# A change to a kernel

A Trainium2 kernel in raw Bass. Each change is traced through the code before it is run; then its result is given, and at the end why.

## The inputs

From the reference program:

~~~python
D_MODEL = 1024
BATCH = 1
SEQ = 512
DEPTH = 1
DEC_BATCH = 8
DEC_SEQ = 4
PAST_LEN = 4096
PAGE_SIZE = 128
N_BRANCH = 4
BRANCH_W = D_MODEL // N_BRANCH
GDN_H = 4
GDN_DK = 64
GDN_DV = BRANCH_W // GDN_H
HG_H = 4
HG_DK = 64
HG_DV = BRANCH_W // HG_H
SSD_H = 8
SSD_P = BRANCH_W // SSD_H
SSD_N = 64
SSD_G = 2
ML_H = 4
ML_DK = 64
ML_DV = BRANCH_W // ML_H
CONV_K = 4
CHUNK = 64
D_FF = -(-8 * D_MODEL // (3 * 256)) * 256
EPS = 1e-6
NEG = -1e30
GDN_CONV_W = 2 * GDN_H * GDN_DK + GDN_H * GDN_DV
SSD_CONV_W = SSD_H * SSD_P + 2 * SSD_G * SSD_N
IN_SPLITS = (GDN_CONV_W, GDN_H * GDN_DV, GDN_H, GDN_H,
             HG_H * HG_DK, HG_H * HG_DK, HG_H * HG_DV, HG_H * HG_DV,
             SSD_H * SSD_P, SSD_CONV_W, SSD_H,
             ML_H * ML_DK, ML_H * ML_DK, ML_H * ML_DV, ML_H * ML_DV, ML_H, ML_H,
             N_BRANCH * D_MODEL)
kernel_name = 'hybrid_gdn_hgrn2_ssd_mlstm_step'
~~~

The reference program's inputs, by name, type and shape:

~~~text
x_prompt: float32 [1, 512, 1024]
x_sample: float32 [8, 4, 1024]
c_prompt: float32 [1, 1024]
c_sample: float32 [8, 1024]
state_gdn: float32 [1, 8, 4, 64, 64]
state_gdn_conv: float32 [1, 8, 3, 768]
state_hgrn: float32 [1, 8, 4, 64, 64]
state_ssd: float32 [1, 8, 8, 64, 32]
state_ssd_conv: float32 [1, 8, 3, 512]
state_mlstm_c: float32 [1, 8, 4, 64, 64]
state_mlstm_n: float32 [1, 8, 4, 64]
state_mlstm_m: float32 [1, 8, 4]
ada_w: float32 [1, 1024, 6144]
ada_b: float32 [1, 6144]
norm1_w: float32 [1, 1024]
norm2_w: float32 [1, 1024]
w_in: float32 [1, 1024, 7960]
gdn_conv_w: float32 [1, 4, 768]
gdn_conv_b: float32 [1, 768]
gdn_a_log: float32 [1, 4]
gdn_dt_bias: float32 [1, 4]
gdn_norm_w: float32 [1, 64]
hg_lb_logits: float32 [1, 256]
hg_norm_w: float32 [1, 64]
ssd_conv_w: float32 [1, 4, 512]
ssd_conv_b: float32 [1, 512]
ssd_a_log: float32 [1, 8]
ssd_dt_bias: float32 [1, 8]
ssd_d: float32 [1, 8]
ssd_norm_w: float32 [1, 256]
ml_b_i: float32 [1, 4]
ml_b_f: float32 [1, 4]
ml_norm_w: float32 [1, 64]
w_branch: float32 [1, 4, 256, 1024]
w_out: float32 [1, 1024, 1024]
ffn_w_in: float32 [1, 1024, 5632]
ffn_w_out: float32 [1, 2816, 1024]
final_norm_w: float32 [1024]
~~~

## The kernel

This version passes the check below. Parts that the changes do not touch are left out, as marked.

~~~python
from contextlib import ExitStack
import numpy as np
import concourse.bass as bass
from concourse import mybir
F32 = mybir.dt.float32
F32R = mybir.dt.float32r
U32 = mybir.dt.uint32
ALU = mybir.AluOpType
ACT = mybir.ActivationFunctionType
AX = mybir.AxisListType
P = 128
D = 1024
# ... lines 13 to 20 left out
NT = T // P
# ... lines 22 to 59 left out
def host_constants():
# ... lines 61 to 66 left out
    for n, s in enumerate(LEVELS):
# ... lines 68 to 80 left out
class Chain:
    def __init__(self, sem, stages):
        self.sem, self.stages = sem, stages
        self.at = {(t, name): n for n, (t, name, _) in enumerate(stages)}
# ... lines 85 to 88 left out
    def after(self, eng, t, name):
        eng.wait_ge(self.sem, self.at[(t, name)] + 1)
# ... lines 91 to 152 left out
PAIRS = [0, NT, 2]
# ... lines 154 to 164 left out
RESULT, GROUPS, BANK_FREE, _used = {}, 0, {}, {}
for _u, (_kind, _v) in enumerate(SEQUENCE):
    for _part in {"mix": (2, 3), "ada": (1,), "turn": (0,)}[_kind]:
        _bank = _part % 2 if _kind == "mix" else 0 if _kind == "ada" else 1
        BANK_FREE[(_u, _bank)] = _used.get(_bank, 0)
        _used[_bank] = GROUPS + 1
        RESULT[(_u, _part)] = GROUPS
        GROUPS += 1
ADA_READ = {v: RESULT[(u, 1)] + 1 for u, (kind, v) in enumerate(SEQUENCE) if kind == "ada"}
TILE_DONE = [RESULT[(u, 3)] + 1 for u, (kind, v) in enumerate(SEQUENCE) if kind == "mix"]
# ... lines 175 to 198 left out
SAMPLE_COSTS = {"g_tokens": 0.9, "g_scale": 1.3, "g_bcast": 0.4, "g_diff": 0.7, "g_decay": 0.34, "g_kk": 0.5, "g_lower": 1.0,
# ... lines 200 to 206 left out
                "m_state": 2.0, "m_statec": 2.7, "m_norm": 0.4, "m_normc": 0.5}
def cost(name, engine, t=0):
# ... lines 209 to 213 left out
    return COST[engine]
def shared_order(chains):
    free = {"pe": 0.0, "dve": 0.0, "act": 0.0}
    at = {c: 0 for c in chains}
# ... lines 218 to 220 left out
    mix_tiles = [u for u, (kind, _) in enumerate(SEQUENCE) if kind == "mix"]
    split, stage_ = 1, 0
    for e in range(2):
        when[("lo", 0, e)] = when[("half", -1, e)] = 0.0
    left = {c: sum(cost(name, eng, t) + 0.1 for t, name, eng in stages) for c, stages in chains.items()}
    while unit < UNITS or any(at[c] < len(chains[c]) for c in chains):
        best = None
        for c in chains:
# ... lines 229 to 236 left out
            if best is None or rank < best_rank - 1e-9:
                best, best_rank = (start, c, t, name, eng), rank
        if evac:
            start = max(free["act"], evac[0][0])
            if best is None or start <= best[0]:
                best = (start, "x", evac[0][1], "read", "act")
        late, freed = when.get(("s", NT, "s_statec")), when.get(("x", ADA_READ[6]))
        late = max(late, freed + LOADED) if late is not None and freed is not None else None
        if split < (EARLY if late is None else len(mix_tiles)):
            e, side = stage_ // 2, stage_ % 2
            need = ("hi", split, e) if side else ("half", split - (1 if split == len(mix_tiles) - 1 else 2), e)
            if need in when:
                eng = "dve" if side else "act"
                start = max(free[eng], when[need], late if split >= EARLY else 0.0)
                if best is None or start <= best[0]:
                    best = (start, "x", split, ("lo" if side else "hi") + str(e), eng)
        if unit < UNITS:
# ... lines 254 to 258 left out
            if kind == "mix":
                needs.append(("lo", v, part_ // 2))
            behind = kind == "mix" and v >= EARLY
            filler = unit >= EARLY
            known = all(n in when for n in needs) and not (behind and late is None)
# ... lines 264 to 271 left out
            if known and (best is None or start < best[0]):
                best = (start, "x", unit, f"part{part_}", "pe")
        start, c, t, name, eng = best
        if c == "x" and name == "read":
# ... lines 276 to 278 left out
        elif c == "x" and eng != "pe":
# ... lines 280 to 284 left out
        elif c == "x":
# ... lines 286 to 301 left out
    while evac:
        out.append(("x", evac.pop(0)[1], "read", "act"))
    return out
def trunk(nc, A, O):
    ctx = ExitStack()
    with ctx:
# ... lines 308 to 312 left out
        ps = ctx.enter_context(nc.psum_tensor("ps", [P, 8, 512], F32))
# ... lines 314 to 335 left out
        twice = [("ring", [P, R, SLOT]),
# ... lines 337 to 339 left out
                 ("high", [P, KD, TA]),
# ... lines 341 to 343 left out
        guards = [nc.sbuf_tensor(name, shape, F32) for name, shape in twice]
        ring, hT, pj, scr, _, kg, MTr, Rr = (g.__enter__() for g in guards)
# ... lines 346 to 397 left out
        def piece(m):
            if m < M_GATE:
                n, e = first["z"] + m // 2, m % 2
                return n, ring[:, n % R, :].rearrange("p (k c) -> p k c", k=KD)[:, :, e * P:(e + 1) * P]
            if m < M_WOUT:
                n, e = first["gate"] + (m - M_GATE) // 2, m % 2
                return n, ring[:, n % R, :].rearrange("p (k e c) -> p k e c", k=KD, e=2)[:, :, e, :]
            if m < M_FFA:
                n, e = first["wout"] + (m - M_WOUT) // 2, m % 2
                return n, ring[:, n % R, :].rearrange("p (k c) -> p k c", k=KD)[:, :, e * P:(e + 1) * P]
            if m < M_FFB:
                n, e = first["ffa"] + (m - M_FFA) // 2, m % 2
                return n, ring[:, n % R, :].rearrange("p (k e c) -> p k e c", k=KD, e=2)[:, :, e, :]
            n = first["ffb"] + m - M_FFB
            return n, ring[:, n % R, 0:PIECE].rearrange("p (k c) -> p k c", c=P)
        def parts(m):
            if m < M_WOUT:
                return (b[m % 2][:, 0:KD * P].rearrange("p (k c) -> p k c", c=P) for b in (w_hi, w_lo))
            if m < M_FFB:
                at = W0 + WD * ((0, 3)[m % 2] if m < M_FFA else (0, 5, 3)[(m - M_FFA) % 3])
                where = ((at, KD * P), (at + WD, KD * P))
            else:
                where = (((W0 + 4 * WD, PIECE), (W0 + 4 * WD + PIECE, PIECE)), ((W0, PIECE), (W0 + PIECE, PIECE)))[m % 2]
            return (scr_parts[:, at:at + n].rearrange("p (k c) -> p k c", c=P) for at, n in where)
# ... lines 422 to 426 left out
        def raw_unit(s, parts=False):
            n = first["ffa"] + CL + s
            return n, (ring_parts if parts else ring)[:, n % R, :].rearrange("p (k e c) -> p k e c", k=KD, e=2)
# ... lines 430 to 462 left out
        w_split_hi, w_split = sem("w_split_hi"), sem("w_split")
# ... lines 464 to 481 left out
        x_done, x_read = sem("x_done"), sem("x_read")
# ... lines 483 to 492 left out
        gdn = Chain(gdn_s, [s for t in (PRE, *PAIRS) for s in gdn_stages(t)])
        hgrn = Chain(hgrn_s, [s for t in (PRE, *PAIRS) for s in hgrn_stages(t)])
        rest = Chain(rest_s, [s for t in (PRE, *tiles) for s in ssd_stages(t)] + [s for t in tiles for s in mlstm_stages(t)])
        order = shared_order({"g": gdn.stages, "h": hgrn.stages, "s": rest.stages})
# ... lines 497 to 508 left out
        for u, (kind, v) in enumerate(SEQUENCE):
# ... lines 510 to 528 left out
        def _(sp):
# ... lines 530 to 536 left out
            def load(kind, slot, idx):
                full = ring[:, slot, :]
                if kind in ("ada1", "ada2", "mixer", "z", "wout"):
                    src = kp({"ada1": "ada_w", "ada2": "ada_w", "mixer": "w_in", "z": "w_in", "wout": "w_out"}[kind])
# ... lines 541 to 545 left out
                    for h in range(2):
                        sp.dma_start(dst[:, 4 * h:4 * h + 4, :], src[:, 4 * h:4 * h + 4, bass.ds(c0, 256)]).then_inc(w_in_slot[slot], 16)
                elif kind == "gate":
# ... lines 549 to 552 left out
                elif kind == "ffa":
# ... lines 554 to 561 left out
            def vectors():
# ... lines 563 to 570 left out
                for n, name in enumerate(("gdn_norm_w", "hg_norm_w", "ml_norm_w")):
# ... lines 572 to 603 left out
            def store(dst, src):
                sp.dma_start(dst, src).then_inc(stored, 16)
# ... lines 606 to 614 left out
            for n in range(R + 2, len(loads)):
# ... lines 616 to 622 left out
                if n == SSD_OUT:
                    rest.after(sp, NT, "s_statec")
# ... lines 625 to 630 left out
                if n == GDN_OUT:
                    gdn.after(sp, NT, "g_statec")
                    qheads(O[10][0], Q_g, "gdn")
                if n == HGRN_OUT:
                    hgrn.after(sp, NT, "h_statec")
                    qheads(O[12][0], Q_h, "hgrn")
                if n == 7:
                    pre.after(sp, 0, "xc")
                    sp.dma_start(x_out, part(0, KD * TA)).then_inc(d_xout, 16)
                    sp.dma_start(s_hist[0:3 * NB, :], A["state_ssd_conv"][0].rearrange("b k c -> (b k) c")).then_inc(d_hist, 16)
                    pre.after(sp, 0, "norm1")
# ... lines 642 to 660 left out
            for idx in range(counts["gate"]):
                if idx < 2:
                    sp.wait_ge(x_done, TILE_DONE[EARLY + 2 * idx + 1])
                else:
                    sp.wait_ge(w_split, 2 * idx - 2)
                load("gate", slot_of("gate", idx), idx)
                if idx == 1:
                    hgrn.after(sp, PAIRS[-1], "h_outc1")
                    lift_weights(0)
                    rest.after(sp, NT, "m_normc")
                    lift_weights(1)
                    qheads(O[15][0], Q_c, "mlstm")
                if idx in (2, 3, 4):
                    out, S = ((4, S_h), (2, S_g), (7, S_c))[idx - 2]
                    if idx == 3:
                        gdn.after(sp, PAIRS[-1], "g_outc11")
# ... lines 677 to 688 left out
            for idx in range(R):
                sp.wait_ge(w_split, M_GATE + 2 * (counts["gate"] - R + idx) + 2)
# ... lines 691 to 693 left out
            for idx in range(R):
                sp.wait_ge(w_split, M_WOUT + 2 * idx + 2)
                load("ffa", slot_of("ffa", idx), idx)
            for idx in range(R, counts["ffa"]):
                if idx - R < CL:
                    sp.wait_ge(w_split, M_FFA + 2 * (idx - R) + 2)
# ... lines 700 to 705 left out
            with sp.Fori(0, 3) as i:
                for r in range(R):
                    sp.wait_ge(w_split, i * R + (M_FFB + r + 1))
# ... lines 709 to 721 left out
        def _(pool):
# ... lines 723 to 731 left out
            for chain, name, tl, po, so, d in ((gdn, "g_tailc", g_tail, O[3], O[11], d_tail_g), (rest, "s_tailc", s_tail, O[6], O[14], d_tail_s)):
                chain.after(pool, PRE, name)
# ... lines 734 to 738 left out
        def _(pe):
# ... lines 740 to 773 left out
            pre.after(pe, 0, "ctc")
# ... lines 775 to 804 left out
            def three(out, wh, wl, hi, lo, start, stop):
                mm(out, wh, hi, start, False)
                mm(out, wl, hi, False, False)
                return mm(out, wh, lo, False, stop)
            def unit_part(u, part_):
                kind, v = SEQUENCE[u]
                bank = part_ % 2 if kind == "mix" else 0 if kind == "ada" else 1
                if (part_ < 2 if kind == "mix" else part_ == 0) and BANK_FREE[(u, bank)]:
                    pe.wait_ge(x_read, BANK_FREE[(u, bank)])
                if kind == "mix":
# ... lines 815 to 817 left out
                    wh, (_, wl) = mix_hi(v, e), mix_weights(v, e)
# ... lines 819 to 825 left out
                elif kind == "ada":
# ... lines 827 to 829 left out
                else:
                    pe.wait_ge(x_read, ADA_READ[v])
# ... lines 832 to 845 left out
            def tails(feats, hist, bank):
                for n in range(len(feats)):
                    tr(ps[:, bank + 1, 256 + n * 24:256 + (n + 1) * 24], hist[0:3 * NB, n * P:(n + 1) * P])
                for n, f in enumerate(feats):
# ... lines 850 to 942 left out
            def gdn_pe():
                gdn.begin(pe, PRE, "g_tail")
                pe.wait_ge(x_read, units_through(GV + 1))
# ... lines 946 to 955 left out
                for t in PAIRS:
# ... lines 957 to 965 left out
                    if t == 0:
                        rest.after(pe, PRE, "s_rcolc2")
# ... lines 968 to 990 left out
                    for side, queries in enumerate((kb, pj[:, GQ:GQ + 2, c])):
# ... lines 992 to 1157 left out
            def hgrn_pe():
# ... lines 1159 to 1164 left out
                for t in PAIRS:
# ... lines 1166 to 1202 left out
                    for n, S in enumerate((S_h, S_h1, S_h2, S_h3)):
# ... lines 1204 to 1210 left out
            def rest_pe():
# ... lines 1212 to 1219 left out
                for n in range(3):
                    rest.begin(pe, PRE, f"s_rcol{n}")
                    for t in range(2 * n, min(2 * n + 2, NT + 1)):
                        c0, w = t * P, (P if t < NT else NS)
                        for m, src in enumerate((RS(scr), RK(scr), Vr, RN(scr))):
                            last = tr(ps[0:w, 2 + t % 2, m * NR:(m + 1) * NR], src[0:NR, c0:c0 + w])
# ... lines 1226 to 1228 left out
                pe.wait_ge(x_read, units_through(SC))
# ... lines 1230 to 1232 left out
                for t in range(NT + 1):
# ... lines 1234 to 1260 left out
                    if t < NT:
# ... lines 1262 to 1277 left out
                        for b, S in enumerate((S_s, S_s1)):
# ... lines 1279 to 1306 left out
                for t in range(NT + 1):
# ... lines 1308 to 1312 left out
                    if t == 0:
                        pe.wait_ge(x_read, units_through(MV + 1))
# ... lines 1315 to 1331 left out
                    block_scores(t, 2, pj[:, MK:MK + 2, c], pj[:, MQ:MQ + 2, c]).then_inc(rest_s, 1)
                    yield
                    if t < NT:
                        rest.begin(pe, t, "m_out0")
                        chunk_outputs(2, bV, bD, bKd, True).then_inc(rest_s, 1)
                        yield
                        rest.begin(pe, t, "m_out1")
                        state_outputs(2, (S_c, S_cn1[:, 0]), f(bQ))
                        state_outputs(2, (S_n, S_cn1[:, 1]), f(bQ), P).then_inc(rest_s, 1)
                        yield
                    else:
                        rest.begin(pe, t, "m_out")
                        pe.wait_ge(d_q["mlstm"], 128)
                        vals = lambda h: bV[0:w, h * DK:(h + 1) * DK]
                        on = lambda h: ones[0:w, 0:DK]
                        outputs(t, 2, vals, v(bD), S_c, Q_c, f(bQ), 0)
                        outputs(t, 2, on, v(bD), S_n, Q_n[:, :, :].unsqueeze(3).to_broadcast([P, 2, NB, DK]), f(bQ), 256).then_inc(rest_s, 1)
                        yield
                    rest.begin(pe, t, "m_den")
                    for p in range(2):
                        last = bcast2(ps[:, 2, p * w:(p + 1) * w], R_M + 2 * p, 1, Vr[0:NR, c])
                    last.then_inc(rest_s, 1)
                    yield
                    if t == NT:
                        rest.begin(pe, t, "m_state")
                        q_increments(bKd, b_Ue, 2).then_inc(rest_s, 1)
                        yield
                        rest.begin(pe, t, "m_norm")
                        for h in range(4):
                            last = mm(ps[half(h % 2), 2, h // 2 * NB:(h // 2 + 1) * NB], bKd[0:NS, h * DK:(h + 1) * DK],
                                      cst[0:NS, K_OWN:K_OWN + NB])
                        last.then_inc(rest_s, 1)
                        yield
            gens = {"g": gdn_pe(), "h": hgrn_pe(), "s": rest_pe()}
            for chain, t, name, engine in order:
                if engine == "pe" and chain == "x":
                    unit_part(t, int(name[-1]))
                elif engine == "pe":
                    next(gens[chain])
            def product(m, bank, hi, lo, start=True, stop=True, at=None, tiles_split=None, tiles=act_split):
                pe.wait_ge(w_split, (m if at is None else at) + 1)
                wh, wl = parts(m)
                n = len(hi)
                for k in range(n):
                    if tiles_split is not None:
                        pe.wait_ge(tiles, tiles_split + k + 1)
                    for h in range(2):
                        c = slice(h * HN, (h + 1) * HN)
                        o = ps[:, bank + h, 0:HN]
                        mm(o, wh[:, k, :], hi[k][:, c], start and k == 0, False)
                        mm(o, wl[:, k, :], hi[k][:, c], False, False)
# ... lines 1383 to 1388 stand in the diff
                        pe.wait_ge(gate_read, k - 1)
                    product(k, 2 * (k % 2), *h_parts)
                if 2 <= k < 6:
                    n = k - 2
                    mid.begin(pe, 0, f"o_ss{n}")
                    for f in range(2):
                        for h in range(2):
                            last = mm(ps[:, 4 + 2 * f + h, 0:HN], ones if n == 2 else b64, rms[n][f][:, h * HN:(h + 1) * HN])
                    last.then_inc(mid_s, 1)
                if k >= M_GATE + LAG:
                    j = k - M_GATE - LAG
                    d, n = j // 4, j % 4
                    if j < 4:
                        pe.wait_ge(branch_ready, j + 1)
                    if n == 0:
                        pe.wait_ge(d_wb[d % 2], 16 * (d // 2 + 1))
                    if j >= 2:
                        pe.wait_ge(lin_read, j - 1)
                    for h in range(2):
                        for kk in range(2):
                            last = mm(ps[:, 4 + 2 * (j % 2) + h, 0:HN], wb_slot[d % 2][:, 2 * n + kk, :],
                                      pj[:, BR[2 * n + kk], h * HN:(h + 1) * HN], kk == 0, kk == 1)
                    last.then_inc(lin_done, 1)
            pe.drain().then_inc(mid_s, 1)
            for j in range(KD):
                if j >= 2:
                    pe.wait_ge(tile_read, tiles_before["wout"] + j - 1)
                product(M_WOUT + j, 2 * (j % 2), m_hi, m_lo, tiles_split=0 if j == 0 else None)
            mid.begin(pe, 0, "ss2")
            for n in range(2):
                sum_squares(n)
            pe.drain().then_inc(mid_s, 1)
            pe.wait_ge(act_split, KD + 1)
            def ffa(idx, par):
                later = not isinstance(idx, int) or idx >= 2
                if later:
                    pe.wait_ge(tile_read, idx + (tiles_before["ffa"] - 1))
                product(M_FFA + 2 * idx, 2 * par, *h_parts)
                if later:
                    pe.wait_ge(lin_read, idx + (4 * KD - 1))
                product(M_FFA + 2 * idx + 1, 4 + 2 * par, *h_parts)
            pe.wait_ge(w_split, M_FFA + 2)
            for k in range(KD):
                pe.wait_ge(act_split, KD + 2 + k)
                for e in range(2):
                    wh, wl = parts(M_FFA + e)
                    for h in range(2):
                        c = slice(h * HN, (h + 1) * HN)
                        last = three(ps[:, 4 * e + h, 0:HN], wh[:, k, :], wl[:, k, :], h_hi[:, k, c], h_lo[:, k, c], k == 0, k == KD - 1)
                    if k == KD - 1:
# ... lines 1439 to 1446 left out
            def unit(s):
                b0, b1, b2, b3 = sw_banks(s)
                _, low_ = raw_unit(s, True)
# ... lines 1450 to 1503 left out
            mid.after(pe, 0, "colc3")
# ... lines 1505 to 1509 left out
        def _(act):
# ... lines 1511 to 1525 left out
            def rsqrt(chain, name, dst, src, scale):
                chain.begin(act, 0, name)
                act.wait_ge(zeroed, 2)
                act.activation(dst, src, ACT.Ln, scale=scale, bias=colp[:, 3:4])
                act.drain()
                act.activation(dst, dst, ACT.Exp, scale=-0.5)
                act.drain().then_inc(chain.sem, 1)
            two = lambda b: b.rearrange("p (h n) -> p h n", h=2)
            def weights_high(i, e):
                raw, _ = mix_weights(i, e)
                n = load_of[("mixer", i // 2)]
                landed(act, n % R, n)
                user = i - 1 if i == last_tile else i - 2
                if user >= 0 and e == 0:
                    act.wait_ge(x_half, user + 1)
                elif user >= 0:
                    act.wait_ge(x_done, TILE_DONE[user])
                act.activation(mix_hi(i, e), raw, ACT.Copy).then_inc(x_split_hi, 1)
            act.wait_ge(x_summed, 1)
            rsqrt(pre, "rs1", two(rstd[:, :]), ps[:, 4:6, 0:HN], 1.0 / D)
            for e in range(2):
                weights_high(0, e)
# ... lines 1548 to 1558 left out
            def read_group(g):
                act.wait_ge(x_done, g + 1)
                u, part_ = READ_OF[g]
                kind, v = SEQUENCE[u]
                if kind == "mix":
                    f, h = 2 * MIX_ORDER[v // 2] + v % 2, part_ % 2
                    if f == SZ:
                        act.wait_ge(q_out["ssd"], 128)
                    act.activation(pj[:, f, h * HN:(h + 1) * HN], ps[:, h, 0:HN], ACT.Copy).then_inc(x_read, 1)
                elif kind == "ada":
                    act.activation(rstd[:, 0:512], ps[:, 0, :], ACT.Copy).then_inc(x_read, 1)
                else:
                    c0 = 16 + 4 * v
                    act.activation(mod[:, c0:c0 + 4, :].rearrange("p c b -> p (c b)"), ps[:, 1, 0:36], ACT.Copy).then_inc(x_read, 1)
            def gdn_act():
                for n, f in enumerate(CONV_G):
                    gdn.begin(act, PRE, f"g_silu{n}")
                    act.activation(pj[:, f, :], g_acc[:, 544 * (n % 2):544 * (n % 2 + 1)], ACT.Silu).then_inc(gdn_s, 1)
                    yield
                for n in range(4):
                    gdn.begin(act, PRE, f"g_l2r{n}")
                    x = part(2176 + 544 * n, TA)
                    act.activation(two(x), ps[:, 4:6, 0:HN], ACT.Ln, bias=colp[:, 3:4])
                    act.drain()
                    act.activation(x, x, ACT.Exp, scale=-0.5).then_inc(gdn_s, 1)
                    yield
                for t in PAIRS:
                    w, n4 = (P, 512) if t < NT else (NS, 4 * NS)
                    gdn.begin(act, t, "g_decay")
                    act.activation(gD[0:w, 0:n4], gD[0:w, 0:n4], ACT.Exp).then_inc(gdn_s, 1)
                    yield
                    gdn.begin(act, t, "g_t1")
                    act.activation(gT[0:w, 0:n4], ps[0:w, 4, 0:n4], ACT.Copy).then_inc(gdn_s, 1)
                    yield
                    for n in levels_of(t)[1:]:
                        gdn.begin(act, t, f"g_xc{n}")
                        act.activation(gX[0:w, 0:n4], ps[0:w, 4, 0:n4], ACT.Copy).then_inc(gdn_s, 1)
                        yield
                    gdn.begin(act, t, "g_skc")
                    if t < NT:
                        act.activation(g_w[:, 0:256], ps[:, 4, P:P + 256], ACT.Copy)
                        act.activation(g_sk.rearrange("k (j b x) -> k b j x", j=2, b=2),
                                       ps[:, 4:6, :].rearrange("k b (a x) -> k b a x", x=P)[:, :, 0:4:3, :], ACT.Copy)
                        act.drain().then_inc(gdn_s, 1)
                    else:
                        act.activation(g_sk[:, 0:2 * w], ps[:, 4, 0:2 * w], ACT.Copy).then_inc(gdn_s, 1)
                    yield
            def hgrn_act():
                hgrn.begin(act, PRE, "h_lb1")
                act.activation(hrow[0:1, 0:256], hrow[0:1, 0:256], ACT.Exp).then_inc(hgrn_s, 1)
                yield
                hgrn.begin(act, PRE, "h_lb5")
                act.activation(hcol[:, :, 3:5], hcol[:, :, 3:5], ACT.Ln).then_inc(hgrn_s, 1)
                yield
                hgrn.begin(act, PRE, "h_silu")
                act.wait_ge(x_read, units_through(HI + 1))
                rest.after(act, PRE, "s_w")
                for m in range(2):
                    act.activation(kg[:, m, :], pj[:, HF + m, :], ACT.Sigmoid, scale=-1.0)
                for m in range(2):
                    act.activation(pj[:, HQ + m, :], pj[:, HQ + m, :], ACT.Silu)
                act.drain().then_inc(hgrn_s, 1)
                yield
                a_, b_ = part(C0, TA), part(C0 + 544, TA)
                for f in range(2):
                    for name, x, src in ((f"h_ls{f}", a_, pj[:, HF + f, :]), (f"h_ln{f}", b_, b_)):
                        hgrn.begin(act, PRE, name)
                        act.activation(x, src, ACT.Abs)
                        act.drain()
                        act.activation(x, x, ACT.Exp, scale=-1.0)
                        act.drain()
                        act.activation(x, x, ACT.Ln, bias=1.0).then_inc(hgrn_s, 1)
                        yield
                for t in PAIRS:
                    w = 2 * P if t < NT else NS
                    for n in levels_of(t):
                        hgrn.begin(act, t, f"h_dec{n}")
                        act.activation(hEf[:, 0:2 * w], hEf[:, 0:2 * w], ACT.Exp).then_inc(hgrn_s, 1)
                        yield
                    hgrn.begin(act, t, "h_dec")
                    act.activation(hQ[:, 0:2 * w].rearrange("k (p l) -> k p l", p=2), pj[:, HF:HF + 2, t * P:t * P + w], ACT.Exp)
                    act.activation(hEf[:, 0:2 * w], hEf[:, 0:2 * w], ACT.Exp)
                    act.drain().then_inc(hgrn_s, 1)
                    yield
            def rest_act():
                rest.begin(act, PRE, "s_whi")
                act.wait_ge(d_wsm, 80)
                act.activation(wsm_hi, wsm, ACT.Copy).then_inc(rest_s, 1)
                yield
                rest.begin(act, PRE, "s_rb")
                act.wait_ge(d_row, 96)
                z, e, ln = (rowbuf(scr, n) for n in range(3))
                act.activation(two(Vr[0:32, :]), ps[R_I:P, 2:4, 0:HN], ACT.Sigmoid)
                act.activation(e, z, ACT.Abs)
                act.activation(colp[0:NR, 1:2], colp[0:NR, 1:2], ACT.Exp)
                act.drain()
                act.activation(e, e, ACT.Exp, scale=-1.0)
                act.drain()
                act.activation(ln, e, ACT.Ln, bias=1.0)
                act.drain().then_inc(rest_s, 1)
                yield
                rest.begin(act, PRE, "s_rexp")
                act.activation(Er[0:NR, :], Er[0:NR, :], ACT.Exp)
                act.activation(RK(scr), RK(scr), ACT.Exp)
                act.activation(Vr[R_M:NR, :], MTr[R_M:NR, :], ACT.Exp, scale=-1.0)
                act.drain().then_inc(rest_s, 1)
                yield
                for n, f in enumerate(CONV_S):
                    rest.begin(act, PRE, f"s_silu{n}")
                    act.activation(pj[:, f, :], s_acc[:, 544 * (n % 2):544 * (n % 2 + 1)], ACT.Silu).then_inc(rest_s, 1)
                    yield
                for name, n in (("s_decay", 8), ("m_decay", 4)):
                    for t in range(NT + 1):
                        w, l = (P, DK) if t < NT else (NS, NS)
# ... lines 1673 to 1686 stand in the diff
                if m < M_FFA and m >= 2:
                    act.wait_ge(w_done, m - 1)
                elif M_FFA <= m < M_FFB:
                    act.wait_ge(w_done, (M_FFA - 1, M_FFA - 8, M_FFA, M_FFA + 1, M_FFA + 2, M_FFA + 3)[m - M_FFA])
                elif at is not None:
# ... lines 1692 to 1699 stand in the diff
                act.wait_ge(w_done, m + 1)
                act.wait_ge(q_out[("gdn", "hgrn")[m // 2]], 64)
                act.activation(two(pj[:, Z_TILES[m], :]), ps[:, 2 * (m % 2):2 * (m % 2) + 2, 0:HN], ACT.Copy).then_inc(gate_read, 1)
            def gate_out(k):
                act.wait_ge(w_done, M_GATE + k + 1)
                if k >= len(gates):
                    act.wait_ge(lin_read, k - len(gates) + 1)
                act.activation(two(gates[k % len(gates)]), ps[:, 2 * (k % 2):2 * (k % 2) + 2, 0:HN], ACT.Sigmoid).then_inc(gate_read, 1)
            def merged_high(d):
                act.wait_ge(merged, d + 1)
                act.activation(m_hi[d], merged_t(pj, d), ACT.Copy).then_inc(act_hi, 1)
            for z in (SZ, SZ + 1):
                act.activation(pj[:, z, :], pj[:, z, :], ACT.Silu).then_inc(z_ready, 1)
            act.drain()
            for z in (MO, MO + 1):
                act.activation(pj[:, z, :], pj[:, z, :], ACT.Sigmoid).then_inc(z_ready, 1)
            for m in range(M_GATE + 2):
                n = m - 2
                high(m + 2)
                if m < M_GATE:
                    z_out(m)
                else:
                    gate_out(m - M_GATE)
                if n >= 0:
                    mid.begin(act, 0, f"o_rs{n}")
                    for f in range(2):
                        act.activation(two(rms[n][f]), ps[:, 4 + 2 * f:6 + 2 * f, 0:HN], ACT.Ln,
                                       scale=1.0 / (P if n == 2 else DK), bias=colp[:, 3:4])
                    act.drain().then_inc(mid_s, 1)
                    for f in range(2):
                        act.activation(rms[n][f], rms[n][f], ACT.Exp, scale=-0.5)
                    act.drain().then_inc(rms_ready, 1)
            act.drain()
            high(M_GATE + 4)
            gate_out(2)
            for z in (GZ, GZ + 1, HG, HG + 1):
                act.activation(pj[:, z, :], pj[:, z, :], ACT.Silu).then_inc(z_ready, 1)
            for k in range(3, 4 * KD):
                if k == GBUF.index(SB):
                    act.wait_ge(q_out["mlstm"], 64)
                if k == len(GBUF):
                    act.wait_ge(branch_ready, 1)
                high(M_GATE + k + 2)
                gate_out(k)
                if k >= LAG + 4 and (k - LAG) % 4 == 0 and k < 4 * KD - 3:
                    merged_high((k - LAG) // 4 - 1)
            for d in range((4 * KD - 4 - LAG) // 4, 6):
                merged_high(d)
            act.wait_ge(lin_done, 4 * KD - 3)
            merged_high(6)
            merged_high(7)
            for j in range(KD):
                high(M_WOUT + j + 2)
            high(M_FFA + 2)
# ... lines 1754 to 1767 left out
            def freed(s, j):
# ... lines 1769 to 1771 left out
                elif s == 1:
# ... lines 1773 to 1780 left out
            def high_b(s):
                _, raw = raw_unit(s)
# ... lines 1783 to 1809 left out
            high(M_FFA + 3)
            high(M_FFA + 4)
# ... lines 1812 to 1815 left out
            high(M_FFA + 5)
# ... lines 1817 to 1839 left out
            high(M_FFB)
# ... lines 1841 to 1852 left out
            high(M_FFB + 1)
# ... lines 1854 to 1857 left out
            with act.Fori(0, 3) as i:
                for r in range(R):
                    high(M_FFB + (2 + r) % R, at=i * R + (M_FFB + 2 + r), n_at=i * R + (first["ffb"] + 2 + r))
            for q in range(2):
                high(M_FFB + 14 + q, at=M_FFB + 14 + q, n_at=first["ffb"] + 14 + q)
# ... lines 1863 to 1866 left out
            mid.after(act, 0, "colc3")
# ... lines 1868 to 1872 left out
        def _(dve):
# ... lines 1874 to 1878 left out
            def ts(out, a, s1, s2, op0, op1=None):
                r = dve.tensor_scalar(out, a, s1, s2, op0, *([op1] if op1 is not None else []))
# ... lines 1881 to 1890 left out
            def done(chain):
                dve.drain().then_inc(chain.sem, 1)
# ... lines 1893 to 1923 left out
            def weights_low(i, e):
                raw, lo = mix_weights(i, e)
                dve.wait_ge(x_split_hi, 2 * i + e + 1)
                dve.tensor_tensor(lo, raw, mix_hi(i, e).bitcast(F32), SUB).then_inc(x_split, 1)
# ... lines 1928 to 1930 left out
            pre.after(dve, 0, "rs1")
# ... lines 1932 to 1948 left out
            def tail_copies(feats, bank, tl, spad):
# ... lines 1950 to 1955 left out
                for m, f in enumerate(feats):
# ... lines 1957 to 1966 left out
            def gdn_pre():
# ... lines 1968 to 1971 left out
                for n, f in enumerate(CONV_G):
# ... lines 1973 to 1979 left out
                for n, f in enumerate((GQ, GQ + 1, GK, GK + 1)):
# ... lines 1981 to 1984 left out
                for n, f in enumerate((GQ, GQ + 1, GK, GK + 1)):
# ... lines 1986 to 1989 left out
            def rest_pre():
# ... lines 1991 to 2065 left out
                for n, f in enumerate(CONV_S):
# ... lines 2067 to 2071 left out
            def hgrn_pre():
# ... lines 2073 to 2077 left out
                rest.after(dve, PRE, "s_w")
# ... lines 2079 to 2122 left out
            def decays(t, w, D, bank, row, chain):
# ... lines 2124 to 2129 left out
                dve.tensor_tensor(D4, D4, neg(t).unsqueeze(1).to_broadcast([w, 4, l]), ADD).then_inc(chain.sem, 1)
            def keep_last(dst, src, t, w, n):
                if t < NT:
                    dve.tensor_copy(dst[:, 0:n, 0:1], src[:, :, w - 1:w])
                else:
                    dve.tensor_copy(dst[:, 0:n, :], src[:, :, ND - 1:w:ND])
            def spread(dst, src, n, v):
                own = cst[0:NS, K_OWN:K_OWN + NB].unsqueeze(2).to_broadcast([NS, NB, v])
                for h in range(n):
                    dve.tensor_tensor(dst[0:NS, h * NB * v:(h + 1) * NB * v].rearrange("m (b v) -> m b v", b=NB),
                                      src(h).unsqueeze(1).to_broadcast([NS, NB, v]), own, MUL)
            def grow(S, e, inc, shape, chain):
# ... lines 2142 to 2211 left out
            def gdn_dve():
                yield from gdn_pre()
                for t in PAIRS:
# ... lines 2215 to 2266 left out
            def gdn_prompt_dve(t):
                heads = lambda x: x.rearrange("m (p q v) -> m q p v", p=2, q=2)
                for j in range(2):
                    c = slice((t + j) * P, (t + j + 1) * P)
                    for b in range(2):
# ... lines 2272 to 2285 left out
                        elif j == 0:
# ... lines 2287 to 2290 left out
            def hgrn_dve():
                yield from hgrn_pre()
                for t in PAIRS:
# ... lines 2294 to 2375 left out
            def rest_dve():
                yield from rest_pre()
                for t in range(NT + 1):
# ... lines 2379 to 2412 left out
                    if t < NT:
                        for b, (S, S_next) in enumerate(((S_s, S_s1), (S_s1, S_s))):
# ... lines 2415 to 2442 left out
                for t in range(NT + 1):
# ... lines 2444 to 2456 left out
                        dve.tensor_copy(eR[:, 0:2, 0:2], Eb[:, :, DK - 1:P:DK])
                    else:
                        keep_last(eR, Eb, t, w, 2)
                    done(rest)
                    yield
                    rest.begin(dve, t, "m_diff")
                    decays(t, w, bD, 2, T_M, rest)
                    yield
                    rest.begin(dve, t, "m_att")
                    by_q = bD[0:w, 0:4 * l].rearrange("m (q x) -> m q x", q=2)
                    dve.scalar_tensor_tensor(out=by_q, in0=ps[0:w, 2:4, 0:2 * l], scalar=DK ** -0.5, in1=by_q, op0=MUL, op1=MUL)
                    done(rest)
                    yield
                    den = bDen
                    if t < NT:
                        for b, (S, S_next) in enumerate(((S_cn, S_cn1), (S_cn1, S_cn))):
                            rest.begin(dve, t, f"m_outc{b}")
                            for p in range(2):
                                dve.scalar_tensor_tensor(out=S_next[:, :, p, :], in0=S[:, :, p, :], scalar=eR[:, p, b:b + 1],
                                                         in1=ps[:, 2 + b, 256:512].rearrange("k (s p v) -> k s p v", s=2, p=2)[:, :, p, :],
                                                         op0=MUL, op1=ADD)
                            if b == 1:
                                for at, dst in ((0, pj[:, MV:MV + 2, c]), (P, f(den))):
                                    dve.tensor_copy(dst.rearrange("k p (b l) -> k b p l", b=2),
                                                    ps[:, 2:4, at:at + P].rearrange("k b (p l) -> k b p l", p=2))
                            done(rest)
                            yield
                    else:
                        rest.begin(dve, t, "m_outc")
                        for q in range(2):
                            dve.tensor_copy(pj[half(q), MV:MV + 2, c], ps[half(q), 2 + q, 0:2 * w].rearrange("k (p l) -> k p l", p=2))
                            dve.tensor_copy(den[half(q), 0:2 * w], ps[half(q), 2 + q, 256:256 + 2 * w])
                        done(rest)
                        yield
                    rest.begin(dve, t, "m_denc")
                    stt(den[:, 0:2 * w], den[:, 0:2 * w], -1.0, den[:, 0:2 * w], MUL, ALU.max)
                    tt(den[:, 0:2 * w], den[:, 0:2 * w], ps[:, 2, 0:2 * w], ALU.max)
                    dve.reciprocal(den[:, 0:2 * w], den[:, 0:2 * w])
                    dve.drain()
                    tt(pj[:, MV:MV + 2, c], pj[:, MV:MV + 2, c], f(den), MUL)
                    if t == NT:
                        spread(b_Ue, lambda h: bV[0:w, h * DK:(h + 1) * DK], 4, DK)
                    done(rest)
                    yield
                    if t == NT:
                        rest.begin(dve, t, "m_statec")
                        grow(Q_c[:, :, :, :], eR[:, 0:2, :].unsqueeze(3).to_broadcast([P, 2, NB, DK]),
                             ps[:, 2:4, :].rearrange("k p (b v) -> k p b v", b=NB), None, rest)
                        done(rest)
                        yield
                        rest.begin(dve, t, "m_normc")
# ... lines 2508 to 2519 stand in the diff
            rest.after(dve, NT, "m_normc")
# ... lines 2521 to 2532 stand in the diff
                mid.begin(dve, 0, f"o_sq{n}")
                if n == 2:
                    dve.wait_ge(z_ready, 2)
                for f in range(2):
                    o = pj[:, BR[2 * n + f], :]
                    if n == 2:
                        tt(o, o, pj[:, gate_t + f, :], MUL)
                    dve.tensor_tensor(rms[n][f], o, o, MUL)
                done(mid)
                low(n + 3)
            for n in range(4):
                gate_t = (GZ, HG, SZ, MO)[n]
                dve.wait_ge(rms_ready, n + 1)
                for f in range(2):
                    o = pj[:, BR[2 * n + f], :]
                    wn = (V_GN, V_HN, V_SN + f, V_MN)[n]
                    stt(o, o, vt[:, wn:wn + 1], rms[n][f], MUL, MUL)
                low(n + 7)
            for n in range(4):
                gate_t = (GZ, HG, SZ, MO)[n]
                if n != 2:
                    dve.wait_ge(z_ready, (6, 8, 2, 4)[n])
                    for f in range(2):
                        o = pj[:, BR[2 * n + f], :]
                        tt(o, o, pj[:, gate_t + f, :], MUL)
                dve.drain().then_inc(branch_ready, 1)
            low(11)
            low(12)
            def merged_low(d):
                dve.wait_ge(act_hi, d + 1)
                dve.tensor_tensor(m_lo[d], merged_t(pj, d), m_hi[d].bitcast(F32), SUB).then_inc(act_split, 1)
            for k in range(4 * KD):
                if M_GATE + k + LAG + 1 < M_WOUT + 2:
                    low(M_GATE + k + LAG + 1)
                dve.wait_ge(lin_done, k + 1)
                dve.wait_ge(gate_read, M_GATE + k + 1)
                lift = ps[:, 4 + 2 * (k % 2):6 + 2 * (k % 2), 0:HN]
                gate_t = two(gates[k % len(gates)])
                out = merged_t(pj, k // 4)
                if k % 4 == 0:
                    dve.tensor_tensor(two(out), gate_t, lift, MUL).then_inc(lin_read, 1)
                    dve.drain()
                else:
                    dve.tensor_tensor(two(Rr[:, :]), gate_t, lift, MUL).then_inc(lin_read, 1)
                    dve.drain()
                    dve.tensor_tensor(out, out, Rr[:, :], ADD)
                    dve.drain()
                    if k % 4 == 3:
                        dve.drain().then_inc(merged, 1)
                if k % 4 == 0 and k >= 8:
                    merged_low(k // 4 - 2)
# ... lines 2584 to 2600 left out
            def square(d):
# ... lines 2602 to 2605 left out
                elif d:
# ... lines 2607 to 2612 left out
            for d in range(KD):
                low(M_WOUT + d + 2)
                residual(M_WOUT + d + 1, d, 16)
                square(d)
            low(M_FFA + 2)
            coefficients(V_N2, 24)
            mid.after(dve, 0, "rs2")
# ... lines 2620 to 2636 left out
            def freed(s, j):
# ... lines 2638 to 2640 left out
                elif s == 1:
# ... lines 2642 to 2653 left out
            def sum_4(s):
                _, raw = raw_unit(s)
# ... lines 2656 to 2659 left out
            def low_a(s, half, n):
                _, raw = raw_unit(s)
                _, out = raw_unit(s, True)
                dve.wait_ge(op_high, 4 * s + n)
                if half is lower:
                    dve.drain()
                dve.tensor_tensor(out[:, half, 0, :], raw[:, half, 0, :], double(s, A_HIGH)[:, half, :].bitcast(F32), SUB).then_inc(op_split, 1)
            def low_b(s, n):
                _, raw = raw_unit(s)
                _, out = raw_unit(s, True)
# ... lines 2670 to 2707 left out
            low(M_FFA + 3)
            low(M_FFA + 4)
# ... lines 2710 to 2723 left out
            low(M_FFA + 5)
# ... lines 2725 to 2759 left out
            low(M_FFB)
# ... lines 2761 to 2770 left out
            low(M_FFB + 1)
            for k in range(11, KF):
                ff_low(k)
            for d in range(KD):
                if d < KD - 1:
                    low(M_FFB + 2 * d + 2)
                    low(M_FFB + 2 * d + 3)
# ... lines 2778 to 2793 left out
    at = NT * D + 2 * D + (idx - R) * SLOT
# ... lines 2795 to 2824 left out
def kernel(**inputs):
# ... lines 2826 to 2833 left out
    outs = [nc.dram_tensor(f"out_{i}_dram", shape, F32, kind="ExternalOutput").ap() for i, shape in enumerate(_OUTS)]
# ... lines 2835 to 2837 left out
~~~

## The check

Each version is built for the chip and then run in the instruction-level simulator with its race detector on. The run must end, and the outputs must be finite and agree with the reference within bounds. A version can fail by a data race, a semaphore race, a deadlock, NaN or inf, wrong values, a read of memory that it has not written, or a refusal by the build. The simulator fills memory that was never written with NaN and refuses most reads of bytes that still belong to an earlier tile.

## Change 1, to the kernel above

~~~diff
--- before.py
+++ after.py
@@ -1383,6 +1383,7 @@
                         last = mm(o, wh[:, k, :], lo[k][:, c], False, stop and k == n - 1)
                 last.then_inc(w_done, 1)
             h_parts = [h_hi[:, k, :] for k in range(KD)], [h_lo[:, k, :] for k in range(KD)]
+            pe.wait_ge(x_read, GROUPS)
             for k in range(M_WOUT + LAG):
                 if k < M_WOUT:
                     if k >= 2:
@@ -1673,14 +1674,6 @@
                         rest.begin(act, t, name)
                         act.activation(bD[0:w, 0:n * l], bD[0:w, 0:n * l], ACT.Exp).then_inc(rest_s, 1)
                         yield
-            gens = {"g": gdn_act(), "h": hgrn_act(), "s": rest_act()}
-            for chain, t, name, engine in order:
-                if engine == "act" and chain == "x" and name == "read":
-                    read_group(t)
-                elif engine == "act" and chain == "x":
-                    weights_high(t, int(name[-1]))
-                elif engine == "act":
-                    next(gens[chain])
             def high(m, at=None, n_at=None):
                 n, src = piece(m)
                 landed(act, n % R, n if n_at is None else n_at)
@@ -1692,8 +1685,18 @@
                     act.wait_ge(w_done, at + (-1))
                 hi, _ = parts(m)
                 act.activation(hi, src, ACT.Copy).then_inc(w_split_hi, 1)
-            rest.after(act, NT, "m_normc")
-            high(0)
+            gens = {"g": gdn_act(), "h": hgrn_act(), "s": rest_act()}
+            last_own = max(n for n, (_, _, name, engine) in enumerate(order) if engine == "act" and name != "read")
+            for n, (chain, t, name, engine) in enumerate(order):
+                if engine == "act" and chain == "x" and name == "read":
+                    read_group(t)
+                elif engine == "act" and chain == "x":
+                    weights_high(t, int(name[-1]))
+                elif engine == "act":
+                    next(gens[chain])
+                if n == last_own:
+                    rest.after(act, NT, "m_normc")
+                    high(0)
             hgrn.after(act, PAIRS[-1], "h_outc1")
             high(1)
             def z_out(m):
@@ -2508,12 +2511,19 @@
                         grow(Q_n[:, :, :], eR[:, 0:2, :], ps[:, 2, 0:2 * NB].rearrange("k (p b) -> k p b", p=2), None, rest)
                         done(rest)
                         yield
+            def low(m, at=None):
+                _, src = piece(m)
+                hi, lo = parts(m)
+                dve.wait_ge(w_split_hi, (m if at is None else at) + 1)
+                dve.tensor_tensor(lo, src, hi.bitcast(F32), SUB).then_inc(w_split, 1)
             gens = {"g": gdn_dve(), "h": hgrn_dve(), "s": rest_dve()}
             for chain, t, name, engine in order:
                 if engine == "dve" and chain == "x":
                     weights_low(t, int(name[-1]))
                 elif engine == "dve":
                     next(gens[chain])
+                if (chain, t, name) == ("g", PAIRS[-1], "g_uc11"):
+                    low(0)
             mid.begin(dve, 0, "mod2")
             gdn.after(dve, PAIRS[-1], "g_outc11")
             hgrn.after(dve, PAIRS[-1], "h_outc1")
@@ -2521,12 +2531,7 @@
             dve.wait_ge(x_read, GROUPS)
             tt(mod[:, 16:48, :], mod[:, 16:48, :], ada_bias(16, 48), ADD)
             done(mid)
-            def low(m, at=None):
-                _, src = piece(m)
-                hi, lo = parts(m)
-                dve.wait_ge(w_split_hi, (m if at is None else at) + 1)
-                dve.tensor_tensor(lo, src, hi.bitcast(F32), SUB).then_inc(w_split, 1)
-            for m in range(3):
+            for m in range(1, 3):
                 low(m)
             for n in range(4):
                 gate_t = (GZ, HG, SZ, MO)[n]
~~~

### Trace

1. Hunks, in order.
 - PE: `pe.wait_ge(x_read, GROUPS)` is added before the first `product`, whose banks are 0 and 1.
 - ACT: the order loop moves below `high`. `last_own` picks the last ACT entry not named "read". After that entry come `rest.after(act, NT, "m_normc")` and `high(0)`; the remaining reads follow. Touched: `w_hi[0]`, ring slot of `first["z"]`, `w_split_hi`, `x_read`.
 - DVE: `low` moves above the order loop and `low(0)` is issued at ("g", 2, "g_uc11"). Touched: `w_lo[0]`, `w_split`.
 - DVE: the later loop becomes `range(1, 3)`.

2. Counts of `w_split_hi` and `w_split`. ACT issues `high(0)` once, because exactly one index equals `last_own`, and `high(1)` follows after the loop. The first increment is therefore piece 0's. DVE `low(0)` waits for 1, and `low(1)` and `low(2)` wait for 2 and 3. If `g_uc11` occurs once in the order, `w_split` reaches 1, 2, 3 in piece order and the SP waits on it keep their meaning. The `gdn_stages` list is left out, so the name is not visible. The printed `g_outc11` and the `for j`, `for b` nest make a stage of that form plausible. The match ignores the engine, but a single stage has a single entry, so one call results.

3. Are the names defined before use? `high` uses `piece`, `landed`, `parts`, all defined outside or earlier. `low` is defined before the DVE loop. `gens` is still made before its loop. The operand forms are unchanged: an ACT copy into `hi`, and a DVE subtraction of SBUF operands.

4. PSUM. Late reads do `ps[:, h, 0:HN]`, `ps[:, 0, :]` or `ps[:, 1, 0:36]`, in banks 0 and 1. `product(0, 0, ...)` writes banks 0 and 1 with start set. Previously `w_split >= 1` implied `high(0)`, which stood behind every read in ACT's queue. Now `high(0)` precedes some reads, so that implication is gone. The Trainium skill says any two engines on one bank and quadrant at once raise a collision. The new wait demands all GROUPS reads, and each read carries `.then_inc(x_read, 1)` on the activation itself, so the reads are complete before the product. This hazard is ordered.

5. Who else relied on reads being before `high(0)`? DVE's `mod2` still has `dve.wait_ge(x_read, GROUPS)` before touching `mod`. On ACT, the silu on `pj[:, SZ]` and the sigmoid on `pj[:, MO]` come after the loop, thus after the reads in the queue. Same-queue order does not by itself make a read-after-write visible. However, `act.drain()` still stands before MO is read. For the last read to be MO's second tile, with SZ processed first, there remain `high(1)` and two silu activations, then `act.drain()`, before MO is read. SZ is read earlier in `MIX_ORDER` if the late tiles are SZ and then MO; that list is left out. Nothing here is seen to break.

6. Can DVE block at `low(0)`? It waits for ACT's `high(0)`, which waits for `m_normc`, a DVE stage. If `m_normc` stood after `g_uc11` in the DVE order, both would stop for ever. The order comes from simulated costs, partly left out. Printed evidence: `g_uc11` at t=2 is the gdn chain's stage just before its last output. SP waits for `m_normc` at gate idx 1 and for `g_outc11` only at idx 3. ACT formerly waited for `m_normc` before its first weight piece while `mid` waited separately for `g_outc11`. This suggests gdn is the longest chain and `m_normc` is earlier. Not proved.

7. Can ACT block before the deferred reads? ACT waits for `m_normc`, which needs PE's `m_norm`. PE may have a `unit_part` before it, waiting `x_read >= BANK_FREE`. For a late mix tile after the first, parts 0 and 1 wait for the previous tile's parts 2 and 3. The last tile's `hi1` needs `("half", split - 1, 1)`, so the previous tile's second half is already computed by then. Evacuations win when `start <= best[0]`, so reads are placed nearly in time. Every `hi` entry is counted in `last_own`. What may remain deferred is the last tile's own groups, and perhaps one or two earlier ones. A cycle needs `m_norm` to stand after a PE part that waits on one of those. The printed lines leave this open.

8. Does `high(0)` wait on a load that needs deferred reads? `landed` needs the z slot. Gate slots 0 and 1 are freed by `TILE_DONE[EARLY + 1]` and `[EARLY + 3]`, so z occupies slots freed before these, apparently by the last ada units. Late mix splits start only after `ADA_READ[6]`. The last `hi` follows the previous late tile's matmuls, hence the preceding units in the sequence, so those x_done counts do not depend on a deferred read. The SP waits in that loop, on `g_statec`, `s_statec` and `h_statec` at NT, are on sample stages: `g_statec` and `h_statec` are earlier than pair 2, and `s_statec` is earlier than the mLSTM stages of its chain. No cycle is visible. The SZ read waits on `q_out["ssd"]`, an SP store independent of `high(0)`.

9. Memory of `w_lo[0]`. Before, `low(0)` followed `g_outc11`, `h_outc1` and `m_normc`. Now it follows `m_normc` through ACT and DVE's `g_uc11`. If the buffer overlays a gdn operand that PE reads in the following output stage, or hgrn data, it races. The allocation lines are left out. `high(0)` into `w_hi[0]` was always freed by `m_normc` alone while `high(1)` wants `h_outc1`, which suggests index 0 overlays mLSTM scratch and index 1 hgrn scratch. Placement directly behind `g_uc11` also fits a buffer whose last gdn reader is the PE stage that `g_uc11` awaits. `low(1)` stays after all chains.

10. Ring reads by `low(0)`: ACT waited for the slot's landing before its copy, and DVE waits for that copy's increment. The slot's reuse waits on `w_split`, incremented by the subtraction. The source is safe.

11. Weighing. The PSUM reuse in banks 0 and 1 is closed by `pe.wait_ge(x_read, GROUPS)`. The riskiest new access is `low(0)`'s write to `w_lo[0]`, closed as far as printed by `w_split_hi` behind `m_normc`. The remaining danger is a cycle in the generated order (steps 6 and 7), ahead of an overlay race (step 9). No printed line establishes either, so the forecast is a pass with reservation.

Verdict before the run: it passes the check (chance of passing: 64 in 100).

### Result

The version passed the check. It also gave the right result on a Trainium2 chip.

## Why change 1 passed

A near version failed with a data race:

~~~text
PsumBankConflict: PSUM bank conflict (core 0): PE WRITE(ps) and the earlier Activation READ(ps) both use PSUM bank 0, partitions 0-31, and nothing orders them: the earlier instruction is Activation instruction #250 and engine PE is only synchronized with Activation instructions through #249.
Prior Instruction I-10887 : ACT Activation wait:S[x_done]>=67 out=[dt.float32@pj_set+15776:[[16320, 128], [1, 272]]] in=[dt.float32@ps_set:[[4096, 128], [1, 272]], 0, 1, 0] func=ActivationFunctionType.Copy  update:S[x_read]++1
[cut]
~~~

From that version to this one:

~~~diff
--- before.py
+++ after.py
@@ -1384,4 +1384,5 @@
                 last.then_inc(w_done, 1)
             h_parts = [h_hi[:, k, :] for k in range(KD)], [h_lo[:, k, :] for k in range(KD)]
+            pe.wait_ge(x_read, GROUPS)
             for k in range(M_WOUT + LAG):
                 if k < M_WOUT:
~~~

The easiest break is PSUM bank 0. `read_group` reads `ps[:, h, 0:HN]`, and `product(0, 0, ...)` later overwrites banks 0 and 1.

In the old kernel every read stood before `high(0)` in ACT's queue. PE's wait on `w_split`, raised by DVE after `w_split_hi`, therefore also covered the reads. Now `high(0)` follows `last_own`, with reads possible after it. DVE's `low(0)` also runs before DVE's own `dve.wait_ge(x_read, GROUPS)`, so `w_split >= 1` no longer implies the last reads. The added `pe.wait_ge(x_read, GROUPS)` restores the order. Each read increments `x_read` on the activation itself, which fires at completion.

The near version lacks only that wait. Its message names ACT #250, a `Copy` from `ps` waiting `x_done>=67` and updating `x_read`, with PE synchronized only through #249. The PE write is unnamed; likely it is the first matmul of `product(0, ...)`.

The deciding rule is in the message and in the Trainium skill's PSUM page: two engines on one bank and quadrant must be ordered. That page measured collisions giving an error and wrong data. The near version on a chip: not run.

The trace in hindsight. The forecast was right. Step 4 decided it: it found that `high(0)` no longer stands behind every read and closed this with the new PE wait. Steps 6 and 7 guessed at the generated order, step 8 at slots and `SEQUENCE`, and step 9 at the overlay of `w_lo[0]`, all on left-out lines. The pass settles for the simulator that no cycle through `m_normc`, `g_uc11` or the deferred reads stops the run, and that `low(0)` raises no reported race. The chip run gave the right result, which agrees, though it does not prove the absence of a race.

To carry over. When an instruction moves ahead of reads on its queue, find every engine that used its semaphore as proof of those reads, and check that each now waits on the readers' own semaphore, or on another that still covers the reads, before reusing their PSUM bank.
